# A change to a kernel

A Trainium2 kernel in Tile for eight cores. Each change is traced through the code before it is run; then its result is given, and at the end why.

## The inputs

From the reference program:

~~~python
D_MODEL = 1024
BATCH = 1
SEQ = 2048
DEPTH = 1
DEC_BATCH = 1
DEC_SEQ = 2048
PAST_LEN = 128
HEAD_DIM = 64
A_HEADS = 8
A_KV_HEADS = 2
A_GROUP = A_HEADS // A_KV_HEADS
B_HEADS = 8
A_WIDTH = A_HEADS * HEAD_DIM
A_KV_WIDTH = A_KV_HEADS * HEAD_DIM
B_WIDTH = B_HEADS * HEAD_DIM
MIX_WIDTH = A_WIDTH + B_WIDTH
WINDOW = 128
A_BLOCK = 128
ROT_DIM = HEAD_DIM // 4
ROPE_THETA = 500000.0
GRID_W = 64
NA_ROWS_MAX = 8
NA_COLS = 16
NA_COL_BLOCK = 16
NA_KEY_COLS = 32
NA_N_COL_BLOCKS = GRID_W // NA_COL_BLOCK
PLE_DIM = 256
EPS = 1e-6
IN_WIDTHS = (A_WIDTH, A_KV_WIDTH, A_KV_WIDTH, A_WIDTH, B_WIDTH, B_WIDTH, B_WIDTH, B_WIDTH)
IN_WIDTH = sum(IN_WIDTHS)
IN_SPLITS = [int(v) for v in np.cumsum(IN_WIDTHS)[:-1]]
kernel_name = 'hymba_style_window_gqa_neighbourhood_encoder'
_drawn_inputs = setup_float32
def setup_float32(seed: int = 0) -> dict:
    key = jax.random.key(0)
    ks = jax.random.split(key, 16)
    f32 = jnp.float32
    nrm = jax.random.normal
    return {
        'x_prompt': nrm(ks[0], (BATCH, SEQ, D_MODEL), f32),
        'x_sample': nrm(ks[1], (DEC_BATCH, DEC_SEQ, D_MODEL), f32),
        'p_prompt': nrm(ks[2], (DEPTH, BATCH, SEQ, PLE_DIM), f32),
        'p_sample': nrm(ks[3], (DEPTH, DEC_BATCH, DEC_SEQ, PLE_DIM), f32),
        'norm_w': 1.0 + 0.02 * nrm(ks[4], (DEPTH, D_MODEL), f32),
        'w_in': nrm(ks[5], (DEPTH, D_MODEL, IN_WIDTH), f32) * D_MODEL ** -0.5,
        'q_norm_a': 1.0 + 0.02 * nrm(ks[6], (DEPTH, HEAD_DIM), f32),
        'k_norm_a': 1.0 + 0.02 * nrm(ks[7], (DEPTH, HEAD_DIM), f32),
        'sink_a': 0.5 * nrm(ks[8], (DEPTH, A_HEADS), f32),
        'q_norm_b': 1.0 + 0.02 * nrm(ks[9], (DEPTH, HEAD_DIM), f32),
        'k_norm_b': 1.0 + 0.02 * nrm(ks[10], (DEPTH, HEAD_DIM), f32),
        'rpb_b': 0.1 * nrm(ks[11], (DEPTH, B_HEADS, 2 * NA_ROWS_MAX - 1, 2 * NA_COLS - 1), f32),
        'w_out': nrm(ks[12], (DEPTH, MIX_WIDTH, D_MODEL), f32) * MIX_WIDTH ** -0.5,
        'w_ple': nrm(ks[13], (DEPTH, PLE_DIM, D_MODEL), f32) * PLE_DIM ** -0.5,
        'w_ple_gate': nrm(ks[14], (DEPTH, D_MODEL, D_MODEL), f32) * D_MODEL ** -0.5,
    }
def setup_float32(seed=0):
    import zlib
    import numpy as np
    out = dict(_drawn_inputs(seed))
    spreads = {}
    factors = {'norm_w': 8.0,
     'q_norm_a': 8.0,
     'k_norm_a': 8.0,
     'sink_a': 8.0,
     'q_norm_b': 8.0,
     'k_norm_b': 8.0,
     'rpb_b': 8.0,
     'p_prompt': 3.543,
     'p_sample': 3.551,
     'w_ple': 3.537,
     'w_ple_gate': 5.069}
    for name, (base, spread) in spreads.items():
        noise = np.random.default_rng([zlib.crc32(name.encode()), seed]).standard_normal(out[name].shape)
        drawn = base * np.exp(spread * noise) if base else spread * noise
        out[name] = jnp.asarray(drawn.astype(out[name].dtype))
    for name, factor in factors.items():
        out[name] = (out[name] * factor).astype(out[name].dtype)
    return out
def setup_inputs():
    return {k: jnp.asarray(v).astype(jnp.bfloat16) for k, v in setup_float32(0).items()}
~~~

## The kernel

This version passes the check below.

~~~python
import numpy as np
import ml_dtypes
from contextlib import ExitStack
import concourse.bass as bass
import concourse.tile as tile
from concourse import mybir
from concourse.libnrt import (
    PhysicalAddress,
    get_dma_mask_from_physical,
    logical_to_physical_core_id,
)
BF = mybir.dt.bfloat16
F32 = mybir.dt.float32
HF = mybir.dt.float16
ACT = mybir.ActivationFunctionType
ALU = mybir.AluOpType
AX = mybir.AxisListType
NEG = -1e30
EPS = 1e-6
COLS = (384, 512, 512, 384)
VAR = (0, 1, 1, 2)
ROWS = (4, 8, 0, 12)
PIECES = ((0, 0, 1024), (1, 0, 512), (1, 512, 1024), (2, 0, 512), (2, 512, 1024)) + tuple((3, a, a + 256) for a in range(0, 1024, 256))
def input_shard_spec():
    return {}
def _tables():
    bf = ml_dtypes.bfloat16
    ident = np.eye(128, dtype=np.float32).astype(bf)
    inv = np.power(500000.0, -np.arange(0, 16, 2, dtype=np.float64) / 16.0)
    rope = np.zeros((8, 128, 4, 2, 16), np.float32)
    amask = np.full((8, 128, 3, 384), NEG, np.float32)
    bm = [np.full((8, 128, w), NEG, np.float32) for w in (384, 512, 384)]
    p = np.arange(128)
    for core in range(8):
        c = core % 4
        for j in range(4):
            pos = 512 * c + j * 128 + p
            ang = pos[:, None] * inv[None, :]
            rope[core, :, j, 0, :8] = np.cos(ang)
            rope[core, :, j, 0, 8:] = np.cos(ang)
            rope[core, :, j, 1, :8] = -np.sin(ang)
            rope[core, :, j, 1, 8:] = np.sin(ang)
        for v, j in enumerate((0, 1, 3)):
            q = 512 * c + 128 * j + p[:, None]
            k = 512 * c + 128 * (j - 1) + np.arange(384)[None, :]
            ok = (np.abs(k - q) <= 128) & (k >= 0) & (k < 2048)
            amask[core, :, v][ok] = 0.0
        rr, cc = p // 16, p % 16
        row = 8 * c + rr
        rs = np.clip(row - 4, 0, 24)[:, None]
        for v, n in enumerate((0, 1, 3)):
            ri, ci = [], []
            for s in (n, n + 1):
                c0, w = (0, 8) if s == 0 else ((56, 8) if s == 4 else (16 * s - 8, 16))
                for d in range(4):
                    ri.append(np.repeat(ROWS[d] + np.arange(4), w))
                    ci.append(np.tile(c0 + np.arange(w), 4))
            kr = (8 * c - 4 + np.concatenate(ri))[None, :]
            kc = np.concatenate(ci)[None, :]
            cs = np.clip(16 * n + cc - 8, 0, 48)[:, None]
            ok = (kr >= rs) & (kr < rs + 8) & (kc >= cs) & (kc < cs + 16)
            bm[v][core][ok] = 0.0
    bmask = np.concatenate(bm, axis=2)
    return (
        ident,
        rope.reshape(8 * 128, -1),
        amask.reshape(8 * 128, -1).astype(bf),
        bmask.reshape(8 * 128, -1).astype(bf),
    )
def kernel(tc, ins, outs):
    nc = tc.nc
    V, S, G, T, Y = nc.vector, nc.scalar, nc.gpsimd, nc.tensor, nc.sync
    pid = nc.partition_id()
    ident_np, rope_np, amask_np, bmask_np = _tables()
    ident_d = nc.inline_tensor(ident_np, name="c_ident")
    identh_d = nc.inline_tensor(ident_np.astype(np.float16), name="c_identh")
    rope_d = nc.inline_tensor(rope_np, name="c_rope")
    amask_d = nc.inline_tensor(amask_np, name="c_amask")
    bmask_d = nc.inline_tensor(bmask_np, name="c_bmask")
    xs = (ins["x_prompt"][0], ins["x_sample"][0])
    ps = (ins["p_prompt"][0, 0], ins["p_sample"][0, 0])
    w_in = ins["w_in"][0]
    stags = [nc.dram_tensor(f"stag{p}", [8, 128, b - a], BF)[:, :, :] for p, (_, a, b) in enumerate(PIECES)]
    rp = nc.dram_tensor("rp", [1, 136 + 3720 + 136], BF)[:, :]
    ud = nc.dram_tensor("ud", [16, 128, 32], BF)[:, :, :]
    with ExitStack() as es:
        pool = lambda name, bufs: es.enter_context(tc.sbuf_pool(name=name, bufs=bufs))
        psum = lambda name, bufs: es.enter_context(tc.psum_pool(name=name, bufs=bufs))
        cst = pool("cst", 1)
        big = pool("big", 1)
        xp = pool("xp", 2)
        sm = pool("sm", 4)
        wk = pool("wk", 2)
        fp = pool("fp", 4)
        sp = pool("sp", 4)
        pp = pool("pp", 4)
        pp2 = pool("pp2", 2)
        spp = psum("spp", 2)
        mmp = psum("mmp", 3)
        ptp = psum("ptp", 2)
        opp = psum("opp", 1)
        cidx = pid % 4
        def by_seq(emit):
            with tc.If(pid < 4) as cmp:
                emit(0)
            with cmp.Else():
                emit(1)
        def hand(name, dims):
            return bass.AP(tensor=ins[name], offset=0, ap=dims)
        warm = sm.tile([128, 1], F32, name="ss")
        V.memset(warm[:], 0.0)
        S.activation(out=warm[:], in_=warm[:], func=ACT.Sqrt)
        xn = big.tile([128, 4, 1024], BF, name="xg")
        def load_x(s):
            for j0, j1 in ((0, 1), (1, 2), (2, 3), (3, 4)):
                Y.dma_start(
                    out=xn[:, j0:j1, :],
                    in_=xs[s][bass.ds(cidx * 512 + 128 * j0, 128 * (j1 - j0)), :].rearrange("(j p) d -> p j d", p=128),
                )
        by_seq(load_x)
        nwb = xp.tile([128, 1024], BF, name="x2T")
        S.dma_start(out=nwb[:], in_=hand("norm_w", [[0, 128], [1, 1024]]))
        identh = cst.tile([128, 128], HF, name="identh")
        G.dma_start(out=identh[:], in_=identh_d[:, :])
        def wload(name, c0, n, eng, tag=None):
            tl = big.tile([128, 8, n], BF, name=tag or name)
            src = w_in.rearrange("(k p) n -> p k n", p=128)
            for h in range(2):
                eng.dma_start(out=tl[:, 4 * h : 4 * h + 4, :], in_=src[:, 4 * h : 4 * h + 4, c0 : c0 + n])
            return tl
        w_kva = wload("w_kva", 512, 256, Y)
        rope_t = cst.tile([128, 4, 2, 16], F32, name="rope_t")
        Y.dma_start(out=rope_t[:].rearrange("p a b c -> p (a b c)"), in_=rope_d[bass.ds(pid * 128, 128), :])
        def bcast(name, n):
            tl = cst.tile([128, n], BF, name=name + "_b")
            G.dma_start(out=tl[:], in_=hand(name, [[0, 128], [1, n]]))
            return tl
        qnw = bcast("q_norm_a", 64)
        knw = bcast("k_norm_a", 64)
        sinkb = bcast("sink_a", 8)
        aw = cst.tile([128, 2], BF, name="aw")
        bw = cst.tile([128, 2], BF, name="bw")
        V.memset(aw[:], 1.0)
        def wcols(tl, names, d0):
            for i, nm in enumerate(names):
                for h in range(2):
                    Y.dma_start(out=tl[64 * h + d0 : 64 * h + 64, i : i + 1], in_=bass.AP(tensor=ins[nm], offset=d0, ap=[[1, 64 - d0], [1, 1]]))
        rpt = cst.tile([128, 136], BF, name="rpt")
        V.memset(rpt[:], 0.0)
        Y.dma_start(out=rp[:, 0:136], in_=rpt[0:1, :])
        Y.dma_start(out=rp[:, 3856:3992], in_=rpt[0:1, :])
        Y.dma_start(out=rp[:, 136:3856], in_=hand("rpb_b", [[0, 1], [1, 3720]]))
        w_qa = wload("w_qa", 0, 512, Y)
        wcols(aw, ("q_norm_a", "k_norm_a"), 16)
        amask = cst.tile([128, 3, 384], BF, name="amask")
        Y.dma_start(out=amask[:].rearrange("p a b -> p (a b)"), in_=amask_d[bass.ds(pid * 128, 128), :])
        w_ga = wload("w_ga", 768, 512, Y)
        ident = cst.tile([128, 128], BF, name="ident")
        Y.dma_start(out=ident[:], in_=ident_d[:, :])
        Y.dma_start(
            out=ud.rearrange("c g u -> g c u"),
            in_=bass.AP(tensor=rp.tensor, offset=136 - 4 * 31 + 7, ap=[[31, 128], [-1, 16], [1, 32]]),
        )
        w_kvb = wload("w_kvb", 1792, 1024, Y, "w1024")
        R = big.tile([128, 8, 512], BF, name="ro")
        for rr in range(8):
            Y.dma_start(out=R[16 * rr : 16 * rr + 16, :, :], in_=bass.AP(tensor=ud.tensor, offset=32 * (7 - rr), ap=[[4096, 16], [480, 8], [1, 512]]))
        bmask = big.tile([128, 1280], BF, name="bmp")
        Y.dma_start(out=bmask[:], in_=bmask_d[bass.ds(pid * 128, 128), :])
        wcols(bw, ("q_norm_b", "k_norm_b"), 0)
        w_qgb = big.tile([128, 8, 1024], BF, name="w1024b")
        wsrc = w_in.rearrange("(k p) n -> p k n", p=128)
        Y.dma_start(out=w_qgb[:, :, 0:512], in_=wsrc[:, :, 1280:1792])
        Y.dma_start(out=w_qgb[:, :, 512:1024], in_=wsrc[:, :, 2816:3328])
        wl = {}
        wl["w_ple"] = big.tile([128, 2, 1024], BF, name="w_ple")
        Y.dma_start(out=wl["w_ple"][:], in_=ins["w_ple"][0].rearrange("(k p) n -> p k n", p=128))
        wqk = cst.tile([128, 1], F32, name="wqk")
        wqka = cst.tile([128, 1], F32, name="wqka")
        sink = cst.tile([128, 8], F32, name="sink")
        nsink = cst.tile([128, 8], F32, name="nsink")
        cw = cst.tile([128, 4, 2, 16], F32, name="cw")
        sw = cst.tile([128, 4, 2, 16], F32, name="sw")
        def fold(out, cols):
            V.tensor_tensor(out=out[:], in0=cols[:, 0:1], in1=cols[:, 1:2], op=ALU.mult)
            V.tensor_scalar(out=out[:], in0=out[:], scalar1=0.125, scalar2=None, op0=ALU.mult)
        def prep():
            V.tensor_copy(out=sink[:], in_=sinkb[:])
            for i, wn in ((1, knw), (0, qnw)):
                wv = wn[:, 0:16].unsqueeze(1).to_broadcast([128, 4, 16])
                G.tensor_tensor(out=cw[:, :, i, :], in0=rope_t[:, :, 0, :], in1=wv, op=ALU.mult)
                for b in range(2):
                    wv2 = wn[:, 8 - 8 * b : 16 - 8 * b].unsqueeze(1).to_broadcast([128, 4, 8])
                    G.tensor_tensor(out=sw[:, :, i, 8 * b : 8 * b + 8], in0=rope_t[:, :, 1, 8 * b : 8 * b + 8], in1=wv2, op=ALU.mult)
        Tb = [cst.tile([128, 8, w], BF, name=f"T{v}") for v, w in enumerate((384, 512, 384))]
        def load_tok(dst, src):
            def emit(s):
                for rr in range(8):
                    Y.dma_start(
                        out=dst[16 * rr : 16 * rr + 16, :, :],
                        in_=src[s][bass.ds(cidx * 512 + 64 * rr, 64), :].rearrange("(n c) d -> c n d", c=16),
                    )
            by_seq(emit)
        def build_tables():
            R4 = R[:].rearrange("p h (i u) -> p h i u", u=32)
            for v, mo in ((0, 0), (1, 384), (2, 896)):
                off = 0
                for half in range(2):
                    w = 8 if (v, half) in ((0, 0), (2, 1)) else 16
                    u0 = 8 if (v, half) == (0, 0) else 16 * half
                    for d in range(4):
                        sl = slice(off, off + 4 * w)
                        G.tensor_tensor(
                            out=Tb[v][:, :, sl].rearrange("p h (r u) -> p h r u", u=w),
                            in0=R4[:, :, ROWS[d] : ROWS[d] + 4, u0 : u0 + w],
                            in1=bmask[:, mo + off : mo + off + 4 * w].rearrange("p (r u) -> p r u", u=w).unsqueeze(1).to_broadcast([128, 8, 4, w]),
                            op=ALU.add,
                        )
                        off += 4 * w
                        yield
        hTq = big.tile([128, 8, 512], HF, name="hTq")
        hTk = big.tile([128, 8, 512], HF, name="hTk")
        hTn = big.tile([128, 8, 512], HF, name="hx")
        kT = big.tile([128, 4, 4, 256], HF, name="kT")
        vo = big.tile([128, 3, 512], BF, name="vo")
        vh = big.tile([128, 3, 512], BF, name="vh")
        ve = big.tile([128, 2, 512], BF, name="ve")
        kva = big.tile([128, 6, 2, 128], HF, name="kva")
        qaT = big.tile([128, 4, 2, 512], HF, name="qaT")
        qbT = big.tile([128, 4, 2, 512], HF, name="qbT")
        def zero(eng, qz):
            eng.memset(qz[0:64, :, 1, :], 0.0)
            eng.memset(qz[64:128, :, 0, :], 0.0)
        nhalf = cst.tile([128, 8], F32, name="nhalf")
        V.memset(nhalf[:], -0.5)
        zt = cst.tile([128, 1], F32, name="zt")
        epst = cst.tile([128, 1], F32, name="epst")
        V.memset(epst[:], EPS)
        def rstd(out, ssq, width, early):
            if early:
                S.activation(out=out, in_=ssq, func=ACT.Sqrt, bias=epst[:])
                V.reciprocal(out=out, in_=out)
            else:
                V.tensor_scalar(out=out, in0=ssq, scalar1=EPS, scalar2=None, op0=ALU.add)
                G.tensor_tensor(out=out, in0=out, in1=nhalf[:, 0:width], op=ALU.pow)
        def norm_x(n):
            ss = sm.tile([128, 1], F32, name="ss")
            pj = xp.tile([128, 1024], BF, name="y")
            S.activation(out=pj[:], in_=xn[:, n, :], func=ACT.Square, scale=1.0 / 32.0, accum_out=ss[:])
            rs = sm.tile([128, 1], F32, name="rs")
            rstd(rs[:], ss[:], 1, True)
            yield
            h = xp.tile([128, 1024], HF, name="h")
            V.scalar_tensor_tensor(out=h[:], in0=xn[:, n, :], scalar=rs[:], in1=nwb[:], op0=ALU.mult, op1=ALU.mult)
            pt = ptp.tile([128, 8, 128], HF, name="pt")
            for k in range(8):
                T.transpose(pt[:, k, :], h[:, 128 * k : 128 * k + 128], identh[:])
            yield
            if n in (0, 3):
                V.tensor_copy(out=hTn[:, :, 128 * n : 128 * n + 128], in_=pt[:])
            else:
                S.copy(out=hTn[:, :, 128 * n : 128 * n + 128], in_=pt[:])
            yield
        def permute_k(n):
            for r in (2 * n, 2 * n + 1):
                src = hTn[:, :, 64 * r : 64 * r + 64]
                G.tensor_copy(out=hTk[:, :, 128:512].rearrange("p k (s r c) -> p k s r c", r=8, c=16)[:, :, :, r, :], in_=src[:, :, 8:56].rearrange("p k (s c) -> p k s c", c=16))
                G.tensor_copy(out=hTk[:, :, 0:128].rearrange("p k (e r c) -> p k e r c", e=2, c=8)[:, :, :, r, :], in_=src.rearrange("p k (e c) -> p k e c", c=8)[:, :, 0:8:7, :])
        def permute_q(n):
            for r in (2 * n, 2 * n + 1):
                src = hTn[:, :, 64 * r : 64 * r + 64]
                G.tensor_copy(out=hTq[:].rearrange("p k (n r c) -> p k n r c", n=4, c=16)[:, :, :, r, :], in_=src.rearrange("p k (n c) -> p k n c", c=16))
        def proj(hT, t, w, c0, n, wide=False):
            ps_ = spp.tile([128, 512], F32, name="s") if wide else mmp.tile([128, 512], F32, name="mm")
            for k in range(8):
                T.matmul(ps_[:, 0:n], hT[:, k, 128 * t : 128 * t + 128], w[:, k, c0 : c0 + n], start=(k == 0), stop=(k == 7))
            return ps_
        def sum_rstd(sq, nh, early):
            ss = sm.tile([128, 8], F32, name="hss")
            V.reduce_sum(out=ss[:, 0:nh], in_=sq[:, 0 : nh * 64].rearrange("p (h d) -> p h d", d=64), axis=AX.X)
            rs = sm.tile([128, 8], F32, name="hrs")
            rstd(rs[:, 0:nh], ss[:, 0:nh], nh, early)
            return rs
        def head_rstd(ps_, nh):
            sq = wk.tile([128, 512], BF, name="sq")
            S.activation(out=sq[:, 0 : nh * 64], in_=ps_[:, 0 : nh * 64], func=ACT.Square, scale=0.125)
            return sum_rstd(sq, nh, False)
        def apply_rstd(out, ps_, rs, nh):
            V.tensor_tensor(
                out=out.rearrange("p (h d) -> p h d", d=64),
                in0=ps_[:, 0 : nh * 64].rearrange("p (h d) -> p h d", d=64),
                in1=rs[:, 0:nh].unsqueeze(2).to_broadcast([128, nh, 64]),
                op=ALU.mult,
            )
        def b_v(s):
            vp = proj(hTk, s, w_kvb, 512, 512)
            if s:
                S.copy(out=vo[:, s - 1, :], in_=vp[:])
            else:
                S.copy(out=ve[0:64, 0, :], in_=vp[0:64, :])
                S.copy(out=ve[0:64, 1, :], in_=vp[64:128, :])
        def b_k(s):
            kp = proj(hTk, s, w_kvb, 0, 512)
            rs = head_rstd(kp, 8)
            kn = wk.tile([128, 512], HF, name="kn")
            apply_rstd(kn[:], kp, rs, 8)
            def tail():
                pt = ptp.tile([128, 8, 128], HF, name="pt")
                for i in range(4):
                    T.transpose(pt[:, i, :], kn[:, 128 * i : 128 * i + 128], identh[:])
                if s:
                    V.tensor_copy(out=kT[:, 0:2, :, 64 * s - 32 : 64 * s + 32], in_=pt[:, 0:4, :].rearrange("p i (d c) -> p d i c", d=2))
                else:
                    for e in range(2):
                        V.tensor_copy(
                            out=kT[:, 0:2, :, 224 * e : 224 * e + 32],
                            in_=pt[:, 0:4, 64 * e : 64 * e + 64].rearrange("p i (d c) -> p d i c", d=2),
                        )
            return tail
        def silu_gate(out, ps_):
            th = fp.tile([128, 512], F32, name="f")
            S.activation(out=th[:], in_=ps_[:], func=ACT.Tanh, scale=0.5, bias=zt[:])
            V.scalar_tensor_tensor(out=out, in0=th[:], scalar=1.0, in1=ps_[:], op0=ALU.add, op1=ALU.mult)
        def rope_apply(t4, cv, sv, shape):
            a, b = shape
            ta = sm.tile([128, 8, 16], F32, name="ta")
            tb = sm.tile([128, 8, 16], F32, name="tb")
            ta4 = ta[:, 0 : a * b, :].rearrange("p (a b) d -> p a b d", a=a)
            tb4 = tb[:, 0 : a * b, :].rearrange("p (a b) d -> p a b d", a=a)
            V.tensor_tensor(out=ta4, in0=t4[:, :, :, 0:16], in1=cv(0, 16), op=ALU.mult)
            for h in range(2):
                V.tensor_tensor(out=tb4[:, :, :, 8 * h : 8 * h + 8], in0=t4[:, :, :, 8 - 8 * h : 16 - 8 * h], in1=sv(8 * h, 8 * h + 8), op=ALU.mult)
            V.tensor_tensor(out=t4[:, :, :, 0:16], in0=ta4, in1=tb4, op=ALU.add)
        def a_kv(g):
            kvp = (spp if g else mmp).tile([128, 512], F32, name="s" if g else "mm")
            for t in range(2):
                for k in range(8):
                    T.matmul(kvp[:, 256 * t : 256 * t + 256], hTn[:, k, 128 * (2 * g + t) : 128 * (2 * g + t) + 128], w_kva[:, k, :], start=(k == 0), stop=(k == 7))
            kv2 = kvp[:].rearrange("p (t x) -> p t x", t=2)
            S.copy(out=kva[:, 2 * g + 1 : 2 * g + 3, 1, :], in_=kv2[:, :, 128:256])
            sq = wk.tile([128, 512], BF, name="sq")
            S.activation(out=sq[:, 0:256].rearrange("p (t x) -> p t x", t=2), in_=kv2[:, :, 0:128], func=ACT.Square, scale=0.125)
            yield
            rs = sum_rstd(sq, 4, True)
            yield
            kb = wk.tile([128, 256], HF, name="kb")
            kb4 = kb[:].rearrange("p (t h d) -> p t h d", t=2, h=2)
            V.tensor_tensor(
                out=kb4,
                in0=kv2[:, :, 0:128].rearrange("p t (h d) -> p t h d", h=2),
                in1=rs[:, 0:4].rearrange("p (t h) -> p t h", t=2).unsqueeze(3).to_broadcast([128, 2, 2, 64]),
                op=ALU.mult,
            )
            rope_apply(
                kb4,
                lambda x, y: cw[:, 2 * g : 2 * g + 2, 1, x:y].unsqueeze(2).to_broadcast([128, 2, 2, y - x]),
                lambda x, y: sw[:, 2 * g : 2 * g + 2, 1, x:y].unsqueeze(2).to_broadcast([128, 2, 2, y - x]),
                (2, 2),
            )
            yield
            pt = ptp.tile([128, 8, 128], HF, name="pt")
            for t in range(2):
                T.transpose(pt[:, t, :], kb[:, 128 * t : 128 * t + 128], identh[:])
            S.copy(out=kva[:, 2 * g + 1 : 2 * g + 3, 0, :], in_=pt[:, 0:2, :])
            yield
        def a_q(j):
            early = j in (1, 2)
            qp = proj(hTn, j, w_qa, 0, 512, j in (2, 3))
            sq = wk.tile([128, 512], BF, name="sq")
            S.activation(out=sq[:], in_=qp[:], func=ACT.Square, scale=0.125)
            yield
            rq = sum_rstd(sq, 8, early)
            yield
            qb_ = wk.tile([128, 512], HF, name="kn")
            V.tensor_tensor(
                out=qb_[:].rearrange("p (i a d) -> p a i d", a=2, d=64),
                in0=qp[:].rearrange("p (a i d) -> p a i d", a=2, d=64),
                in1=rq[:].rearrange("p (a i) -> p a i", a=2).unsqueeze(3).to_broadcast([128, 2, 4, 64]),
                op=ALU.mult,
            )
            rope_apply(
                qb_[:].rearrange("p (i a d) -> p i a d", a=2, d=64),
                lambda x, y: cw[:, j, 0, x:y].unsqueeze(1).unsqueeze(1).to_broadcast([128, 4, 2, y - x]),
                lambda x, y: sw[:, j, 0, x:y].unsqueeze(1).unsqueeze(1).to_broadcast([128, 4, 2, y - x]),
                (4, 2),
            )
            yield
            pt = ptp.tile([128, 8, 128], HF, name="pt")
            for i in range(4):
                T.transpose(pt[:, i, :], qb_[:, 128 * i : 128 * i + 128], identh[:])
            for a in range(2):
                sl = slice(64 * a, 64 * a + 64)
                S.activation(out=qaT[sl, :, a, 128 * j : 128 * j + 128], in_=pt[sl, 0:4, :], func=ACT.Copy, scale=wqka[sl])
            yield
        def a_g(j, gab):
            gp = proj(hTn, j, w_ga, 0, 512)
            silu_gate(gab[:, j, :], gp)
        def b_q(n):
            qp = proj(hTq, n, w_qgb, 0, 512)
            rq = head_rstd(qp, 8)
            qn = wk.tile([128, 512], HF, name="kn")
            apply_rstd(qn[:], qp, rq, 8)
            def tail():
                pt = ptp.tile([128, 8, 128], HF, name="pt")
                for i in range(4):
                    T.transpose(pt[:, i, :], qn[:, 128 * i : 128 * i + 128], identh[:])
                S.activation(out=qbT[0:64, :, 0, 128 * n : 128 * n + 128], in_=pt[0:64, 0:4, :], func=ACT.Copy, scale=wqk[0:64])
                V.tensor_scalar(out=qbT[64:128, :, 1, 128 * n : 128 * n + 128], in0=pt[64:128, 0:4, :], scalar1=wqk[64:128], scalar2=None, op0=ALU.mult)
            return tail
        def b_g(n, gab):
            gp = proj(hTq, n, w_qgb, 512, 512)
            silu_gate(gab[:, 4 + n, :], gp)
        class Tile_:
            pass
        def begin():
            t = Tile_()
            t.nm = sm.tile([128, 8], F32, name="nm")
            t.den = sm.tile([128, 8], F32, name="den")
            return t
        def stage_s(t, it):
            it.pb = []
            for h in it.heads:
                s_ps = spp.tile([128, 512], F32, name="s")
                it.qk(h, s_ps)
                kw = 128 * it.nch
                s_sb = sp.tile([128, 512], F32, name="s_sb")
                V.tensor_tensor_reduce(
                    out=s_sb[:, 0:kw], in0=s_ps[:, 0:kw], in1=it.tbl(h), scale=-1.0, scalar=it.init(h),
                    op0=ALU.add, op1=ALU.min, accum_out=t.nm[:, h : h + 1],
                )
                pb = pp.tile([128, 512], BF, name="pb")
                S.activation(out=pb[:, 0:kw], in_=s_sb[:, 0:kw], func=ACT.Exp, scale=-1.0, bias=t.nm[:, h : h + 1], accum_out=t.den[:, h : h + 1])
                it.pb.append(pb)
        def stage_t(t, it):
            pt = ptp.tile([128, 8, 128], BF, name="pt")
            for a in range(2):
                for i in range(it.nch):
                    T.transpose(pt[:, a * it.nch + i, :], it.pb[a][:, 128 * i : 128 * i + 128], ident[:])
            it.pts = pp2.tile([128, 8, 128], BF, name="pts")
            n2 = 2 * it.nch
            if it.idx:
                S.copy(out=it.pts[:, 0:n2, :], in_=pt[:, 0:n2, :])
            else:
                V.tensor_copy(out=it.pts[:, 0:n2, :], in_=pt[:, 0:n2, :])
            if it.idx == 3:
                attn_den(t)
        def stage_o(t, it):
            if it.idx == 0:
                t.o = opp.tile([128, 512], F32, name="o")
            for a, h in enumerate(it.heads):
                for i in range(it.nch):
                    T.matmul(t.o[:, h * 64 : h * 64 + 64], it.pts[:, a * it.nch + i, :], it.pv(h, i), start=(i == 0), stop=(i == it.nch - 1))
            if it.idx == 3:
                t.fin(t)
        def attn_den(t):
            if t.sinks:
                sd = sm.tile([128, 8], F32, name="sd")
                V.tensor_tensor(out=sd[:], in0=t.nm[:], in1=sink[:], op=ALU.add)
                S.activation(out=sd[:], in_=sd[:], func=ACT.Exp)
                V.tensor_tensor(out=t.den[:], in0=t.den[:], in1=sd[:], op=ALU.add)
            V.tensor_scalar(out=t.den[:], in0=t.den[:], scalar1=2.0, scalar2=None, op0=ALU.mult)
            t.rd = sm.tile([128, 8], F32, name="rd")
            V.reciprocal(out=t.rd[:], in_=t.den[:])
        def attn_fin(t, g, store):
            rd = t.rd
            on = wk.tile([128, 512], BF, name="sq")
            V.tensor_tensor(out=on[:].rearrange("p (h d) -> p h d", d=64), in0=t.o[:].rearrange("p (h d) -> p h d", d=64), in1=rd[:].unsqueeze(2).to_broadcast([128, 8, 64]), op=ALU.mult)
            ob = wk.tile([128, 512], BF, name="ob")
            V.tensor_tensor(out=ob[:], in0=on[:], in1=g, op=ALU.mult)
            pt = ptp.tile([128, 8, 128], BF, name="pt")
            for i in range(4):
                T.transpose(pt[:, i, :], ob[:, 128 * i : 128 * i + 128], ident[:])
            store(pt)
        def make_a(j, gab, oT):
            t = begin()
            t.sinks = True
            mv = 0 if j == 0 else (2 if j == 3 else 1)
            def qk(h, s_ps):
                T.matmul(s_ps[:, 0:384], qaT[:, h % 4, h // 4, 128 * j : 128 * j + 128], kva[:, j : j + 3, 0, :], start=True, stop=True)
            def fin(t):
                def store(pt):
                    for r in range(2):
                        dst = oT()[:, 0:4, :].rearrange("p i (n r c) -> p i n r c", n=4, r=8)[:, :, :, 2 * j + r, :]
                        src = pt[:, 0:4, 64 * r : 64 * r + 64].rearrange("p i (n c) -> p i n c", n=4)
                        S.copy(out=dst, in_=src)
                attn_fin(t, gab[:, j, :], store)
            t.fin = fin
            for i in range(4):
                it = Tile_()
                it.heads, it.qk, it.nch, it.idx = (i, i + 4), qk, 3, i
                it.tbl = lambda h: amask[:, mv, :]
                it.init = lambda h: nsink[:, h : h + 1]
                it.pv = lambda h, ch: kva[:, j + ch, 1, 64 * (h // 4) : 64 * (h // 4) + 64]
                yield t, it
        def make_b(n, gab, oT):
            t = begin()
            t.sinks = False
            v = VAR[n]
            def qk(h, s_ps):
                lhsT = qbT[:, h // 2, h % 2, 128 * n : 128 * n + 128]
                k4 = kT[:, :, h // 2, :]
                if n == 0:
                    segs = ((0, 128, k4[:, :, 0:32]), (128, 384, k4[:, :, 32:96]))
                elif n == 3:
                    segs = ((0, 256, k4[:, :, 160:224]), (256, 384, k4[:, :, 224:256]))
                else:
                    segs = ((0, 512, k4[:, :, 64 * n - 32 : 64 * n + 96].rearrange("p d (s c) -> p s d c", s=2)),)
                for a, b, rhs in segs:
                    T.matmul(s_ps[:, a:b], lhsT, rhs, start=True, stop=True)
            chunks = []
            for s in (n, n + 1):
                if s == 0:
                    chunks.append(ve[:, 0, :])
                elif s == 4:
                    chunks.append(ve[:, 1, :])
                else:
                    chunks += [vo[:, s - 1, :], vh[:, s - 1, :]]
            def fin(t):
                def store(pt):
                    S.copy(out=oT()[:, 4:8, 128 * n : 128 * n + 128], in_=pt[:, 0:4, :])
                attn_fin(t, gab[:, 4 + n, :], store)
            t.fin = fin
            for i in range(4):
                it = Tile_()
                it.heads, it.qk, it.nch, it.idx = (2 * i, 2 * i + 1), qk, len(chunks), i
                it.tbl = lambda h: Tb[v][:, h, :]
                it.init = lambda h: 3e38
                it.pv = lambda h, ch: chunks[ch][:, 64 * h : 64 * h + 64]
                yield t, it
        def final(n, oT):
            x2 = xp.tile([128, 1024], BF, name="h")
            x2T = xp.tile([128, 8, 128], BF, name="x2T")
            pt = None
            def out_mm(ps_, hf, k0, k1):
                for k in range(k0, k1):
                    T.matmul(ps_[:], oT[:, k, 128 * n : 128 * n + 128], wl["w_out"][:, k, 512 * hf : 512 * hf + 512], start=(k == 0), stop=(k == 7))
            def p_T():
                pt2 = ptp.tile([128, 8, 128], BF, name="pt")
                for k in range(2):
                    T.transpose(pt2[:, k, :], p_res[:, n, 128 * k : 128 * k + 128], ident[:])
                S.copy(out=pT[:], in_=pt2[:, 0:2, :])
            pT = wk.tile([128, 2, 128], BF, name="pT")
            if n == 3:
                p_T()
                halves = []
                for hf in range(2):
                    halves.append(mmp.tile([128, 512], F32, name="mm"))
                    out_mm(halves[hf], hf, 0, 4)
                yield
            for hf in range(2):
                sl = slice(512 * hf, 512 * hf + 512)
                if n == 3:
                    ps_ = halves[hf]
                    out_mm(ps_, hf, 4, 8)
                else:
                    ps_ = mmp.tile([128, 512], F32, name="mm")
                    out_mm(ps_, hf, 0, 8)
                V.tensor_tensor(out=x2[:, sl], in0=ps_[:], in1=xq[:, n, sl], op=ALU.add)
                if hf == 0 and n < 3:
                    p_T()
                    yield
            for hf in range(2):
                pt = ptp.tile([128, 8, 128], BF, name="pt")
                for k in range(4):
                    T.transpose(pt[:, k, :], x2[:, 512 * hf + 128 * k : 512 * hf + 128 * k + 128], ident[:])
                if hf:
                    V.tensor_copy(out=x2T[:, 4:8, :], in_=pt[:, 0:4, :])
                else:
                    S.copy(out=x2T[:, 0:4, :], in_=pt[:, 0:4, :])
            yield
            y = xp.tile([128, 1024], BF, name="y")
            wd = 256 if n == 3 else 512
            for c0 in range(0, 1024, wd):
                sl, w = slice(c0, c0 + wd), wd
                gp = mmp.tile([128, 512], F32, name="mm")
                for k in range(8):
                    T.matmul(gp[:, 0:w], x2T[:, k, :], wl["w_ple_gate"][:, k, sl], start=(k == 0), stop=(k == 7))
                th = fp.tile([128, 512], F32, name="f")
                S.activation(out=th[:, 0:w], in_=gp[:, 0:w], func=ACT.Tanh, scale=0.5)
                pl = mmp.tile([128, 512], F32, name="mm")
                for k in range(2):
                    T.matmul(pl[:, 0:w], pT[:, k, :], wl["w_ple"][:, k, sl], start=(k == 0), stop=(k == 1))
                u = fp.tile([128, 512], F32, name="f")
                V.scalar_tensor_tensor(out=u[:, 0:w], in0=th[:, 0:w], scalar=1.0, in1=pl[:, 0:w], op0=ALU.add, op1=ALU.mult)
                V.scalar_tensor_tensor(out=y[:, sl], in0=u[:, 0:w], scalar=0.5, in1=x2[:, sl], op0=ALU.mult, op1=ALU.add)
                for p, (pn, a, b) in enumerate(PIECES):
                    if pn == n and b == c0 + wd:
                        send_out(p, y)
                        store_out(p)
                yield
        def phys(arm, dst):
            return logical_to_physical_core_id((arm.logical % 128) - arm.logical % 8 + dst, arm.node_id_4 & 1, trn_type="TRN2")
        def fan_in(arm, dst, srcs):
            return sum(get_dma_mask_from_physical(phys(arm, q), phys(arm, dst)).bit_count() for q in srcs)
        def route(arm, dst):
            ph = phys(arm, dst)
            return dict(
                pid=PhysicalAddress.from_phys(ph).pnc,
                routing_id=arm.pa.rid,
                dma_engine_mask=get_dma_mask_from_physical(arm.pa.phys, ph),
            )
        def halo_send(cc, sem, moves):
            for arm in tc.SwitchCoreId([mybir.EngineType.Pool], n=256):
                r = arm.logical % 8
                q, c = r & 4, r & 3
                up, dn = route(arm, q + (c + 1) % 4), route(arm, q + (c + 3) % 4)
                for to_up, dst, src in moves:
                    cc.remote_dma(dst, src, remote_sem=sem, **(up if to_up else dn))
        def halo_wait(cc, sem, times, acquire):
            for arm in tc.SwitchCoreId([mybir.EngineType.Pool], n=256):
                r = arm.logical % 8
                q, c = r & 4, r & 3
                cc.wait_inc(sem, times * fan_in(arm, r, (q + (c + 1) % 4, q + (c + 3) % 4)), acquire=acquire)
        with tc.collective(replica_groups=[list(range(8))], shared_outs=[*stags, kT[:], vh[:], ve[:], kva[:]], sems=2 + len(PIECES)) as cc:
            def send_out(p, y):
                n, a, b = PIECES[p]
                for arm in tc.SwitchCoreId([mybir.EngineType.Pool], n=256):
                    r = arm.logical % 8
                    cc.remote_dma(stags[p][r], y[:, a:b], remote_sem=cc.sems[2 + p], **route(arm, 0))
            def store_out(p):
                n, a, b = PIECES[p]
                for arm in tc.SwitchCoreId([mybir.EngineType.Pool], n=256):
                    if arm.logical % 8 == 0:
                        cc.wait_inc(cc.sems[2 + p], fan_in(arm, 0, range(8)), acquire=[stags[p]])
                for s in range(2):
                    src = stags[p][4 * s : 4 * s + 4].rearrange("c (r w) d -> (c r) w d", w=16)
                    dst = outs[s][0].rearrange("(b w) d -> b w d", w=64)[:, 16 * n : 16 * n + 16, a:b]
                    Y.dma_start(out=dst, in_=src, cond=pid == 0)
            def send_e():
                halo_send(cc, cc.sems[0], (
                    (1, ve[64:96], ve[32:64]),
                    (0, ve[96:128], ve[0:32]),
                ))
            def send_b():
                halo_send(cc, cc.sems[0], (
                    (1, kT[:, 2], kT[:, 1]),
                    (0, kT[:, 3], kT[:, 0]),
                    (1, vh[0:64], vo[64:128]),
                    (0, vh[64:128], vo[0:64]),
                ))
            late = []
            def defer(tail, depth):
                late.append(tail)
                while len(late) > depth:
                    late.pop(0)()
            def send_a():
                halo_send(cc, cc.sems[1], (
                    (1, kva[:, 0], kva[:, 4]),
                    (0, kva[:, 5], kva[:, 1]),
                ))
            with tc.manual_schedule(engines={mybir.EngineType.DVE, mybir.EngineType.Pool, mybir.EngineType.Activation}):
                nx = [norm_x(j) for j in range(4)]
                kv = [a_kv(g) for g in range(2)]
                qs = [a_q(j) for j in range(4)]
                zero(V, qaT)
                for i in (0, 0, 1, 1, 2, 0, 2, 3, 3, 1, 2, 3):
                    next(nx[i])
                prep()
                for j in range(4):
                    permute_k(j)
                for g in (kv[0], kv[1], kv[0], kv[1], qs[1], kv[0], kv[1], kv[0], qs[2], kv[1]):
                    next(g)
                send_a()
                fold(wqka, aw)
                next(qs[1])
                next(qs[2])
                S.activation(out=nsink[:], in_=sinkb[:], func=ACT.Copy, scale=-1.0)
                S.activation(out=zt[:], in_=epst[:], func=ACT.Copy, scale=0.0)
                for g in (qs[1], qs[0], qs[1], qs[0], qs[2], qs[3], qs[2], qs[3], qs[0], qs[0], qs[3], qs[3]):
                    next(g)
                zero(G, qbT)
                for j in range(4):
                    permute_q(j)
                fold(wqk, bw)
            gab = big.tile([128, 8, 512], BF, name="xg")
            tables = build_tables()
            def late_loads():
                nonlocal xq, p_res
                p_res = big.tile([128, 4, 256], BF, name="bmp")
                load_tok(p_res, ps)
                xq = big.tile([128, 4, 1024], BF, name="hx")
                load_tok(xq, xs)
            def w_late(name, tag):
                wl[name] = big.tile([128, 8, 1024], BF, name=tag)
                Y.dma_start(out=wl[name][:], in_=ins[name][0].rearrange("(k p) n -> p k n", p=128))
            xq = None
            p_res = None
            oT = None
            def fillers():
                a_g(1, gab)
                yield
                a_g(2, gab)
                yield
                a_g(0, gab)
                yield
                b_v(0)
                send_e()
                yield
                defer(b_k(0), 1)
                yield
                for s in (1, 2, 3):
                    b_v(s)
                    yield
                    defer(b_k(s), 1)
                    if s == 3:
                        defer(send_b, 1)
                        w_late("w_out", "w1024")
                    yield
                a_g(3, gab)
                defer(lambda: None, 0)
                late_loads()
                yield
                for n in range(4):
                    tail = b_q(n)
                    yield
                    b_g(n, gab)
                    tail()
                    if n == 3:
                        w_late("w_ple_gate", "w1024b")
                    yield
            fl = fillers()
            def items():
                for j in (1, 2, 0, 3):
                    yield from make_a(j, gab, lambda: oT)
                for n in range(4):
                    yield from make_b(n, gab, lambda: oT)
            hist = []
            gens = {}
            step = 0
            src = None
            sched = {22: 0, 23: 0, 24: 0, 25: 0, 26: 1, 27: 1, 28: 1, 29: 1, 30: 2, 31: 2, 32: 2, 33: 2, 34: 3}
            def unit(n):
                if n not in gens:
                    gens[n] = final(n, oT)
                next(gens[n])
            while True:
                if src is None:
                    src = items()
                for x in range(2):
                    next(tables, None)
                if step == 0:
                    oT = big.tile([128, 8, 512], BF, name="w_qa")
                cur = next(src, None)
                if step == 8:
                    halo_wait(cc, cc.sems[1], 1, [kva[:, 0], kva[:, 5]])
                if step == 16:
                    halo_wait(cc, cc.sems[0], 3, [kT[:, 2:4], vh[:], ve[64:128]])
                if cur:
                    stage_s(*cur)
                next(fl, None)
                hist.append(cur)
                if step >= 1 and hist[step - 1]:
                    stage_t(*hist[step - 1])
                if step >= 2 and hist[step - 2]:
                    stage_o(*hist[step - 2])
                if step in sched:
                    unit(sched[step])
                step += 1
                if step == 36:
                    break
            for n in (3, 3, 3, 3, 3):
                unit(n)
~~~

## The check

Each version is built for the chip and then run in the instruction-level simulator with its race detector on. The run must end, and the outputs must be finite and agree with the reference within bounds. A version can fail by a data race, a semaphore race, a deadlock, NaN or inf, wrong values, a read of memory that it has not written, or a refusal by the build. The simulator fills memory that was never written with NaN and refuses most reads of bytes that still belong to an earlier tile. Tile gives a tile its slot at its first write; tiles of one tag take their slots in the order in which the code first writes them, while other ready work may be reordered; a deadlock over slots is found when the kernel is built.

## Change 1, to the kernel above

~~~diff
--- before.py
+++ after.py
@@ -733,30 +733,31 @@
                 if n not in gens:
                     gens[n] = final(n, oT)
                 next(gens[n])
-            while True:
-                if src is None:
-                    src = items()
-                for x in range(2):
-                    next(tables, None)
-                if step == 0:
-                    oT = big.tile([128, 8, 512], BF, name="w_qa")
-                cur = next(src, None)
-                if step == 8:
-                    halo_wait(cc, cc.sems[1], 1, [kva[:, 0], kva[:, 5]])
-                if step == 16:
-                    halo_wait(cc, cc.sems[0], 3, [kT[:, 2:4], vh[:], ve[64:128]])
-                if cur:
-                    stage_s(*cur)
-                next(fl, None)
-                hist.append(cur)
-                if step >= 1 and hist[step - 1]:
-                    stage_t(*hist[step - 1])
-                if step >= 2 and hist[step - 2]:
-                    stage_o(*hist[step - 2])
-                if step in sched:
-                    unit(sched[step])
-                step += 1
-                if step == 36:
-                    break
+            with tc.manual_schedule(engines={mybir.EngineType.Pool}):
+                while True:
+                    if src is None:
+                        src = items()
+                    if step == 0:
+                        oT = big.tile([128, 8, 512], BF, name="w_qa")
+                    cur = next(src, None)
+                    if step == 8:
+                        halo_wait(cc, cc.sems[1], 1, [kva[:, 0], kva[:, 5]])
+                    if step == 16:
+                        halo_wait(cc, cc.sems[0], 3, [kT[:, 2:4], vh[:], ve[64:128]])
+                    if cur:
+                        stage_s(*cur)
+                    next(fl, None)
+                    hist.append(cur)
+                    if step >= 1 and hist[step - 1]:
+                        stage_t(*hist[step - 1])
+                    if step >= 2 and hist[step - 2]:
+                        stage_o(*hist[step - 2])
+                    if step in sched:
+                        unit(sched[step])
+                    for x in range(3):
+                        next(tables, None)
+                    step += 1
+                    if step == 36:
+                        break
             for n in (3, 3, 3, 3, 3):
                 unit(n)
~~~

### Trace

1. The diff has one site, the main loop.
   - The `while True` body goes inside `with tc.manual_schedule(engines={mybir.EngineType.Pool})`. Pool instructions traced in the loop therefore keep code order. They are the table adds, the `pow` of `rstd`, `halo_send`, `halo_wait`, `send_out` and the wait in `store_out`.
   - `for x in range(2): next(tables, None)` moves from the head of a step to its end and becomes `range(3)`. It touches `Tb[0..2]`, `R` (tag `ro`) and `bmask` (tag `bmp`).
   - The five trailing `unit(3)` calls stay outside the block. No tile, tag, shape, semaphore or wait count changes.

2. Table count. `build_tables` yields once per (v, half, d), so 3*2*4 = 24 adds. At two per step the last pair came at the head of step 11. At three per step, adds 0-2 come at the end of step 0, 9-11 in step 3 and 21-23 in step 7.
   - The first reader is `it.tbl = lambda h: Tb[v][:, h, :]` in `make_b`. `make_a` supplies four items for each of four j, steps 0-15, so the first B item is `stage_s` at step 16. All 24 adds are traced eight steps before it.
   - Columns: v=0 gives 4*4*8 + 4*4*16 = 384, v=1 gives 512, v=2 gives 384, so every column is written before it is read.

3. Is `bmask` still read after `p_res` takes tag `bmp`? `late_loads()` is reached through `fl`.
   - Filler trips: steps 0, 1, 2 are `a_g`; 3 is `b_v(0)` with `send_e`; 4 is `b_k(0)`; 5 to 10 alternate `b_v(s)` and `b_k(s)`; 11 is `a_g(3)`, the deferred send and `late_loads`.
   - The last bmask read is in step 7 and the first write of `p_res` in step 11. In the old order the last pair came just before that filler, so the margin has grown. `R` has no second tenant. This closes.

4. Can Pool's fixed order form a cycle on one core? The order by step is:
   - 0-2: table adds 0-8.
   - 3: `send_e`, then adds 9-11.
   - 4: `pow` for `b_k(0)`, then adds.
   - 6: `pow` for `b_k(1)`, then adds. 7: the last adds.
   - 8: `halo_wait` on `sems[1]`, then `pow` for `b_k(2)`.
   - 10: `pow` for `b_k(3)`. 11: `send_b`.
   - 12 and 14: `pow` for `b_q(0)` and `b_q(1)`.
   - 16: `halo_wait` on `sems[0]`, then `pow` for `b_q(2)`. 18: `b_q(3)`. From 25: output sends and waits.

   Early adds wait only for the `R` and `bmask` loads, issued on Y before the loop. `R` depends on `ud` and `rp`, whose DMAs are also on Y, and none of these needs a later Pool instruction. `send_e` needs `ve[0:64]` from the two `S.copy` lines of `b_v(0)`. Those need `hTk`, written by `permute_k` in the earlier block, and an `mm` slot after three `a_g` results, which ACT and DVE free.

5. When exactly does `send_b` go out, and does it wait for something behind it? `defer(b_k(3), 1)` pops tail 2 and leaves tail 3. `defer(send_b, 1)` pops tail 3 and leaves `send_b`. Step 11's `defer(lambda: None, 0)` runs `send_b`. Its sources `kT[:, 0:2]` come from the tails, whose `pow` are at steps 4, 6, 8 and 10, all earlier in Pool order. Its sources in `vo` come from `b_v(1..3)`. No later Pool work is needed.

6. Can cores now block each other? Steps 8 and 16 put waits in front of Pool work that might have been placed ahead of them before.
   - Step 8 needs the neighbours' `send_a`, emitted in the first block ahead of all loop Pool work. That send needs no halo.
   - Step 16 waits for `3 * fan_in`. Each neighbour sends this core one move in `send_e` and two in `send_b`, total three. A neighbour's `send_b` at step 11 stands behind only its own step 8 wait, which needs only `send_a`.
   - The chain is send_a, step 8, send_b, step 16. It has no back edge, and no increment changes its meaning.

7. Does a blocked Pool hold a slot that the wait needs? At step 8 `b_k(2)` keeps its `mm` bank until `apply_rstd`, which needs the `pow` behind the wait. `mmp` has three banks, and this core's step 8 wait depends on remote increments alone. At step 16 `b_q(2)` holds a bank likewise, while this core's `send_b` has already gone out. Both stalls end. `hrs` has four slots in `sm`, taken in the same order as the `pow` list. `kn` has two, and the depth-1 `defer` runs tail 0 before `kn` 2 is written.

8. Output waits. `sched` finishes n=0 at step 25, n=1 at 29 and n=2 at 33. Piece 0 is traced as `send_out(0, y)` then `store_out(0)`. Core 0's Pool sends its own piece first, then waits for eight senders. The other seven wait for nothing in `store_out`, so their sends do not depend on core 0. For n=1, pieces 1 and 2 follow the same send-then-wait pattern.
   - No `pow` remains after step 18, so the wait holds back only core 0's later sends, and no other core waits for those. Tag `y` has two slots and each is freed by sends already earlier in the order.

9. Does the halo data still precede its readers? `kva[:, 0]` is first read for j=0 and `kva[:, 5]` for j=3. Items run j = 1, 2, 0, 3, so steps 0-7 read `kva` 1..4 and step 8 calls `halo_wait` before `stage_s`. B reads begin at step 16, after that step's `halo_wait`. DVE, ACT and PE are outside the manual set, but `acquire=[...]` ties their reads to the wait, and the diff does not change those arguments.

10. Operands and hazards of the moved adds. They are SBUF-only bf16 adds on GpSimd, which the Trainium skill's PSUM page allows since only PSUM is barred. The skill's GPSIMD page warns that consecutive Pool instructions are not a barrier between Q7 cores. The adds take the same 128 partitions for input and output, and their inputs come from DMA, so no cross-core Pool read arises. The `pow` also works partition by partition.

11. Does anything in the block fit a manual region badly? `send_a` with `SwitchCoreId` on Pool already stands in the first manual block. `late_loads` brings a `tc.If` through `load_tok` into such a block for the first time. Its body holds only Y DMAs, and Y is not in the manual set. Its slots wait for `bmask` (reads end at step 7) and `hTn` (last read by `a_g(3)` just before). The code of `manual_schedule` is not printed, so a refusal there cannot be shown.

12. Weighing. The riskiest new thing is the hard Pool order around the step 8 and step 16 waits. It closes because `send_a`, `send_e` and `defer(lambda: None, 0)` put every needed send before the wait it serves on each core. The table move closes by 24 adds ending at step 7, ahead of both `p_res` and `make_b`. What remains is the unseen handling of `tc.If` in the block. The forecast is a pass.

Verdict before the run: it passes the check (chance of passing: 85 in 100).

### Result

The version passed the check.

## Why change 1 passed

A near version deadlocked:

~~~text
concourse.bass_interp.DeadlockException: Deadlock detected!
Tile w1024b_4119 (needed by I-4120, InstDMACopy from kernel.py::685) is waiting for a slot of tag 'w1024b' (without tag= or offset=, a tile's tag is its name) of pool 'big' (bufs=1); all of that tag's slots are held by w1024b_209.
Tile bmp_3410 (needed by I-3411, BassTileConditionalBlock from kernel.py::104) is waiting for a slot of tag 'bmp' (without tag= or offset=, a tile's tag is its name) of pool 'big' (bufs=1); all of that tag's slots are held by bmp_203.
[cut]
~~~

From that version to this one:

~~~diff
--- before.py
+++ after.py
@@ -755,5 +755,5 @@
                     if step in sched:
                         unit(sched[step])
-                    for x in range(2):
+                    for x in range(3):
                         next(tables, None)
                     step += 1
~~~

The risky place is the second tenant of tag `bmp`. Pool `big` has one buffer, so `p_res` gets the slot only when every read of `bmask` is done, and those reads are the 24 Pool adds of `build_tables`. The new block fixes Pool's order to code order.

With `for x in range(3)` at the end of a step, adds 21-23 are traced in step 7. The filler that calls `late_loads()` runs in step 11, so all reads of `bmask` come first.

The near version had `range(2)` in the same place. Steps 0-10 trace 22 adds, and the last two come at the end of step 11, after `next(fl, None)` has traced the `p_res` loads. Its message says that `bmp_3410`, needed by a `BassTileConditionalBlock`, waits while `bmp_203` holds the slot. That block fits the `tc.If` of `load_tok`. Likely it has a place in Pool's fixed order, ahead of the two adds that must free `bmp_203`; the message does not name them. The `w1024b` wait is likely a consequence: its holder is read by `b_q` and `b_g`, traced later.

The rule the two versions bear out: under a manual order, a single-buffer tile's last reader on an ordered engine must be traced before the new tenant's first write when that write, or the conditional block that holds it, has a place in the same engine's fixed order. The message shows the wait for the slot and the tile that holds it.

On a chip. No chip run of this version is shown, and a pass in the simulator leaves that open.

The trace in hindsight. The forecast was right. Step 3 decided it: last `bmask` read in step 7, `p_res` in step 11.

Steps 4, 6 and 7 are false where they make `halo_wait` hold Pool: "put waits in front of Pool work", "the `pow` behind the wait". Step 8 is false in "the wait holds back only core 0's later sends". By default `wait_inc` executes nothing and holds no engine; later accesses to the `acquire` buffers wait. Step 12 is false in ranking "the hard Pool order around the step 8 and step 16 waits" as the riskiest thing; that was the `bmp` handover.

Step 11 left the unseen handling of `tc.If` open; the pass settles that the build accepts it here.

To carry over. When a loop is put under a manual engine order and readers of a single-buffer tile are moved within it, count the trip of the last read and check that it is traced before the next tenant's first write, especially when that write sits in a conditional block.
